# A change to a kernel

A Trainium2 kernel in raw Bass. Each change is traced through the code before it is run; then its result is given, and at the end why.

## The inputs

From the reference program:

~~~python
D_MODEL = 2048
BATCH = 1
SEQ = 256
DEPTH = 1
DEC_BATCH = 8
DEC_SEQ = 8
PAST_LEN = 2048
PAGE_SIZE = 128
ATT_HEADS = 8
HEAD_DIM = 128
D_ATT = ATT_HEADS * HEAD_DIM
D_CONV = D_MODEL - D_ATT
CONV_WIDTH = 3
DIL_PAIRS = ((128, 1), (512, 4), (2048, 16))
ATT_WINDOW = max(w for w, _ in DIL_PAIRS)
BAND_BLOCK = 128
ROPE_THETA = 10000.0
PEER_HEADS = 8
N_SUBKEYS = 128
N_EXPERTS = N_SUBKEYS * N_SUBKEYS
PEER_KEY_DIM = 256
PEER_TOPK = 16
PEER_TOKEN_BLOCK = 128
PLE_DIM = 256
DEEPNORM_ALPHA = (2.0 * DEPTH) ** 0.25
DEEPNORM_BETA = (8.0 * DEPTH) ** -0.25
LN_EPS = 1e-5
kernel_name = "hymba_dilated_conv_peer_decoder_step"
_drawn_inputs = setup_inputs
def setup_inputs(seed: int = 0) -> dict:
    key = jax.random.key(seed)
    ks = jax.random.split(key, 24)
    nrm = lambda k, shape, s: jax.random.normal(k, shape, jnp.float32) * s
    n_buf = min(ATT_WINDOW, PAST_LEN)
    d_in = 3 * D_ATT + 3 * D_CONV
    return {
        "x_prompt": nrm(ks[0], (BATCH, SEQ, D_MODEL), 1.0),
        "x_sample": nrm(ks[1], (DEC_BATCH, DEC_SEQ, D_MODEL), 1.0),
        "state_attn_k": nrm(ks[2], (DEPTH, DEC_BATCH, n_buf, ATT_HEADS, HEAD_DIM), 1.0),
        "state_attn_v": nrm(ks[3], (DEPTH, DEC_BATCH, n_buf, ATT_HEADS, HEAD_DIM), 1.0),
        "state_conv": nrm(ks[4], (DEPTH, DEC_BATCH, CONV_WIDTH - 1, D_CONV), 1.0),
        "p_prompt": nrm(ks[5], (DEPTH, BATCH, SEQ, PLE_DIM), 1.0),
        "p_sample": nrm(ks[6], (DEPTH, DEC_BATCH, DEC_SEQ, PLE_DIM), 1.0),
        "w_in": nrm(ks[7], (DEPTH, D_MODEL, d_in), D_MODEL ** -0.5),
        "w_conv": nrm(ks[8], (DEPTH, CONV_WIDTH, D_CONV), CONV_WIDTH ** -0.5),
        "w_out": nrm(ks[9], (DEPTH, D_MODEL, D_MODEL), D_MODEL ** -0.5 * DEEPNORM_BETA),
        "ln1_g": 1.0 + nrm(ks[10], (DEPTH, D_MODEL), 0.01),
        "ln1_b": nrm(ks[11], (DEPTH, D_MODEL), 0.01),
        "peer_wq": nrm(ks[12], (DEPTH, D_MODEL, PEER_HEADS * PEER_KEY_DIM), D_MODEL ** -0.5),
        "peer_subkeys": nrm(ks[13], (DEPTH, 2, N_SUBKEYS, PEER_KEY_DIM // 2), (PEER_KEY_DIM // 2) ** -0.5),
        "peer_u": nrm(ks[14], (DEPTH, N_EXPERTS, D_MODEL), D_MODEL ** -0.5),
        "peer_v": nrm(ks[15], (DEPTH, N_EXPERTS, D_MODEL), DEEPNORM_BETA),
        "ln2_g": 1.0 + nrm(ks[16], (DEPTH, D_MODEL), 0.01),
        "ln2_b": nrm(ks[17], (DEPTH, D_MODEL), 0.01),
        "ple_gate": nrm(ks[18], (DEPTH, D_MODEL, D_MODEL), D_MODEL ** -0.5),
        "ple_proj": nrm(ks[19], (DEPTH, PLE_DIM, D_MODEL), PLE_DIM ** -0.5),
    }
def setup_inputs(seed=0):
    import zlib
    import numpy as np
    out = dict(_drawn_inputs(seed))
    spreads = {}
    factors = {}
    for name, (base, spread) in spreads.items():
        noise = np.random.default_rng([zlib.crc32(name.encode()), seed]).standard_normal(out[name].shape)
        drawn = base * np.exp(spread * noise) if base else spread * noise
        out[name] = __import__('jax').numpy.asarray(drawn.astype(out[name].dtype))
    for name, factor in factors.items():
        out[name] = (out[name] * factor).astype(out[name].dtype)
    return out
~~~

## The kernel

This version passes the check below. Parts that the changes do not touch are left out, as marked.

~~~python
import concourse.bass as bass
from concourse import mybir
from contextlib import ExitStack
D = 2048
HEADS, DH = 8, 128
DA = HEADS * DH
DC = D - DA
TP, NB, NS = 256, 8, 8
TS = NB * NS
N = TS + TP
PAST = 2048
KT = D // 128
# ... lines 13 to 15 left out
TILES = [(0, TS), (TS, 128), (TS + 128, 128)]
PH, NK, TOPK = 8, 128, 16
# ... lines 18 to 27 left out
PARTS, OLD_P = 5, 3
# ... lines 29 to 35 left out
NSLOT = 6
DSLOT = 3
PAIRS = PH * TOPK
PE_ROWS = tuple(7 * i + 1 for i in range(18))
VEC_ROWS = [(1, j) for j in range(PAIRS) if j not in PE_ROWS] + [(2, j) for j in range(PAIRS)]
R1, NPE = PAIRS - len(PE_ROWS), len(PE_ROWS)
HALF = D // 2
EG = 4
# ... lines 44 to 49 stand in the diff
OUT_BANKS = ((0, 1, 4, 5), (2, 3, 6, 7))
T_LAST = [(t, g, OUT_BANKS[t // 2][g]) for t in range(3) for g in range(4)]
BUILD_BANKS = (2, 3, 6, 7)
# ... lines 53 to 59 stand in the diff
    f32, f32r, bf16, u32, i32 = (mybir.dt.float32, mybir.dt.float32r, mybir.dt.bfloat16,
                                 mybir.dt.uint32, mybir.dt.int32)
# ... lines 62 to 64 left out
    ds = bass.ds
    KB = 1024
# ... lines 67 to 75 left out
    ovp = o_vp.rearrange("a b (t p) h d -> p (a b t) (h d)", p=128)
    wiew = lambda w: w.rearrange("a (k p) e -> p (a k) e", p=128)
# ... lines 78 to 83 stand in the diff
    used = []
    def at(name, shape, dt, off):
        used.append(name)
        return nc.alloc_sbuf_tensor_at(name, shape, dt, offset=BASE + off)
# ... lines 88 to 91 left out
    sc0 = at("decode_peer_scores", [128, NF // 2, NK], f32, 40 * KB)
    sc0b = at("decode_peer_scores_kept", [128, NF // 2, NK], f32, 76 * KB)
# ... lines 94 to 102 left out
    gm = at("gate_matrix", [128, 2 * 128, NK], f32, 0)
# ... lines 104 to 121 left out
    xt = at("x_tokens", [128, 3, D], f32, 128 * KB)
# ... lines 123 to 130 left out
    dec = at("decode_T", [128, KT, 2 * TS], f32r, 108 * KB)
    thi = at("act_T_hi", [128, KT, N], f32r, 152 * KB)
    tlo = at("act_T_lo", [128, KT, N], f32r, 172 * KB)
    ring = [at(f"expert_rows{i}", [128, D], f32, (152 if i < DSLOT else 96 - 24) * KB + i * 8 * KB) for i in range(NSLOT)]
    xd2 = at("decode_out_tokens", [128, D], f32, 152 * KB)
# ... lines 136 to 142 stand in the diff
    emov = at("one_hot_first_gated", [128, 2, EG, NK], f32, 176 * KB)
    esta = at("one_hot_second", [128, 2, EG, NK], f32, 180 * KB)
    emov_l = at("one_hot_first_late", [128, 2, EG, NK], f32, 184 * KB)
    esta_l = at("one_hot_second_late", [128, 2, EG, NK], f32, 188 * KB)
# ... lines 147 to 192 left out
    ident = small("identity", [128, 128], f32, 4)
# ... lines 194 to 203 left out
    shared = off[0]
# ... lines 205 to 217 left out
    off[0] = shared
    idx_p = small("experts", [128, 2, PAIRS], u32, 4)
    idx_d = small("experts_decode", [128, 64], u32, 4)
    gates = small("gates", [128, 3, 128], f32, 4)
    hdot = small("dots", [128, 3, 128], f32, 4)
    eT = small("expert_parts_T", [128, 2, 2, 128], f32, 4)
    aT = small("expert_weights_T", [128, 2, 128], f32, 4)
# ... lines 225 to 230 stand in the diff
        PS = ctx.enter_context(nc.psum_tensor("psum", [128, 8, 512], f32))
        sem = lambda name: ctx.enter_context(nc.semaphore(name))
# ... lines 233 to 235 left out
        w_hi_ready, w_lo_ready, w_used = sem("w_hi_ready"), sem("w_lo_ready"), sem("w_used")
# ... lines 237 to 248 left out
        kv_in = [sem(f"cache_part_slot{i}_in") for i in range(KVS)]
# ... lines 250 to 263 left out
        u_in = [sem(f"row_slot{i}_in") for i in range(NSLOT)]
        d_in = [sem(f"decode_row_slot{i}_in") for i in range(DSLOT)]
        p_in = [sem(f"transposed_row_slot{i}_in") for i in range(2)]
        pt_ps, pt_ok, pd_mm, pd_rd = (sem("row_block_T_psum"), sem("row_block_T_copied"), sem("row_products"),
# ... lines 268 to 270 left out
        a_ok, aT_ps, aT_ok = sem("weights_ready"), sem("weights_T"), sem("weights_T_copied")
# ... lines 272 to 278 stand in the diff
        v_raw = [sem(f"v_slot{i}_in") for i in range(RL)]
        ah_ok, al_ok, vh_ok = sem("gate_hi_ready"), sem("gate_lo_ready"), sem("v_hi_ready")
# ... lines 281 to 292 left out
        def T_part(use, t, g, low):
            k4, (c0, r) = slice(4 * g, 4 * g + 4), TILES[t]
            if t == 0 and use != 1:
                return (dec2 if use == 2 else dec)[:, k4, TS * low:TS * (low + 1)]
# ... lines 297 to 302 stand in the diff
        deep = lambda g: g >= OPEN
# ... lines 304 to 326 left out
        def _(sp):
            copied = [0]
            def copies(count):
                n = (PAST - NS) * DA // 128
                for _ in range(count):
                    i = copied[0]
                    copied[0] += 1
                    src, dst = ((kst, oks), (vst, ovs))[i // 8 % 2]
# ... lines 335 to 346 left out
            sp.dma_start(ident[:, :], c_ident).then_inc(xd_in, 16)
            sp.dma_start(xt[0:TS, 0, :], xs_v).then_inc(xd_in, 16)
            load_piece(w_in, 0, 0, 0)
            sp.dma_start(xt[:, 1:3, :], xp_v).then_inc(x_in, 16)
            load_piece(w_in, 1, 1, 1)
            sp.dma_start(crow[:, :], st_c.rearrange("a b j d -> (a b j) d")).then_inc(c_in, 16)
            sp.dma_start(subn[:, :, :], subkeys.rearrange("a q k c -> k (a q) c")).then_inc(c_in, 16)
            for dst, src in ((cosb, c_cos), (sinb, c_sin), (mp_add, c_mp_add), (mp_mul, c_mp_mul),
                             (ms_add, c_ms_add), (ms_mul, c_ms_mul), (mc_add, c_mc_add),
                             (mc_mul, c_mc_mul), (iota, c_iota)):
                sp.dma_start(dst[...], src).then_inc(c2_in, 16)
# ... lines 358 to 362 left out
            def load_part(n):
# ... lines 364 to 366 left out
                src = k_parts[b * PARTS + i] if i < PARTS else v_parts[b * PARTS + i - PARTS]
                sp.dma_start(kv[n % KVS][:, :], src).then_inc(kv_in[n % KVS], 16)
# ... lines 369 to 416 left out
            sp.dma_start(xt[:, 1:3, :], xp_v).then_inc(x_in, 16)
            sp.dma_start(xt[0:TS, 0, :], xs_v).then_inc(x_in, 16)
# ... lines 419 to 435 left out
            sp.dma_start(xt[TS:128, 0, :], xt[0:TS, 0, :]).then_inc(pack_in, 16)
            for h in range(2):
                sp.dma_start(xb[64 * h:64 * h + 64, :], xt[64:128, 2, :]).then_inc(xb_in, 16)
            sp.wait_ge(tp_done, 24)
            sp.wait_ge(xb_in, 32)
            sp.dma_start(xt[64:128, 2, :], xt[0:64, 2, :]).then_inc(xa_in, 16)
            sp.wait_ge(w_lo_ready, 80)
            sp.dma_start(plew[:, :, :], wple_v).then_inc(ple_in, 16)
            sp.wait_ge(w_used, 80)
            sp.dma_start(pnat[:, 1:3, :], pp_v).then_inc(ple_in, 16)
            sp.dma_start(pnat[0:TS, 0, :], ps_v).then_inc(ple_in, 16)
# ... lines 447 to 452 stand in the diff
                    sp.wait_ge(x_acc, 1)
# ... lines 454 to 459 left out
                if m == 4:
# ... lines 461 to 466 stand in the diff
                    sp.dma_start(xd2[0:TS, :], ydec[TS:128, :]).then_inc(fold_in, 16)
                    sp.dma_start(ln2[:, 0, :], ln2_g.rearrange("a d -> (a d)").partition_broadcast(128)).then_inc(ln2_in, 16)
                    sp.dma_start(ln2[:, 1, :], ln2_b.rearrange("a d -> (a d)").partition_broadcast(128)).then_inc(ln2_in, 16)
            sp.wait_ge(al_ok, NK)
            for k in range(2):
                load_piece(w_gate, k, 80 + k, k, W_GATE)
            sp.dma_start(pleo[:, 1:3, :], yp_v).then_inc(ple_back, 16)
            sp.dma_start(pleo[0:TS, 0, :], ys_v).then_inc(ple_back, 16)
            for c in range(4):
                load_chunk(w_gate, c, 80 + c * PPC, 2 if c == 0 else 0, (2, 2, 1, 1) if c == 0 else (1, 1, 0, 0), W_GATE)
# ... lines 477 to 485 left out
        def _(pool):
            def low(pc, slot, bufs):
                pool.wait_ge(w_hi_ready, pc + 1)
                r_, h_, l_ = (b[:, slot, :, :] for b in bufs)
                nc.gpsimd.tensor_tensor(l_, r_, h_.bitcast(f32), ALU.subtract).then_inc(w_lo_ready, 1)
            def lows(first, count, bufs=W_MAIN):
# ... lines 492 to 507 stand in the diff
                    pe_row(1)
                if n % 6 == 4 and 2 <= (n + 2) // 6 < NPE:
                    pe_row((n + 2) // 6)
                pool.wait_ge(idx_ok, j // (2 * TOPK) + 1 if t == 1 else 5)
                if n == NSLOT - DSLOT:
                    pool.wait_ge(w_used, 80)
# ... lines 514 to 520 stand in the diff
                else:
                    pool.wait_ge(d_free, i - DSLOT + 1)
                pool.indirect_dma_start(ring[i % DSLOT][:, :], None, u_tab if i < 64 else v_tab,
                                        bass.IndirectOffsetOnAxis(idx_d[:, i % 64:i % 64 + 1], 0)).then_inc(d_in[i % DSLOT], 16)
            pool.wait_ge(pack_rd, 1)
            for i in range(DSLOT):
                decode_row(i)
            for m in range(PIECES):
                if m in DECODE_AT and DECODE_AT[m] + DSLOT < 128:
# ... lines 530 to 534 left out
        def _(act):
            A = nc.scalar.activation
            def hi(pc, slot, bufs=W_MAIN):
                act.wait_ge(w_in_s[slot], (pc - slot) * 8 + 16)
                if not (isinstance(pc, int) and pc < 2):
                    act.wait_ge(w_used, pc - 1)
                A(bufs[1][:, slot, :, :], bufs[0][:, slot, :, :], ACT.Copy).then_inc(w_hi_ready, 1)
# ... lines 542 to 545 left out
            def transposed_hi(use, first=0, last=12):
                for n in range(first, last):
                    t, g, bank = T_ROUNDS[use][0][n]
                    c0, r = TILES[t]
                    act.wait_ge(tp_done, use * 12 + n + 1)
                    A(T_part(use, t, g, 0),
                      PS[:, bank, :].rearrange("p (a c) -> p a c", a=4)[:, :, 0:r], ACT.Copy).then_inc(th_ready, 1)
# ... lines 553 to 556 left out
            A(zbuf[:, :, Z0:ZW].rearrange("p f (b j) -> p f b j", b=NB)[:, :, :, 0:2],
              PS[:, 4, 0:128].rearrange("p (f b j) -> p f b j", f=8, b=NB), ACT.Copy).then_inc(small_ok, 1)
            act.wait_ge(small_T, 2)
            A(subT[:, :, :], PS[:, 5, 0:256].rearrange("p (a c) -> p a c", a=2), ACT.Copy).then_inc(small_ok, 1)
# ... lines 561 to 563 left out
            A(tlo[:, :, 0:TS], dec[:, :, TS:2 * TS].bitcast(f32), ACT.Copy).then_inc(dec_T, 1)
            his(2, 24)
            for j in range(16):
                act.wait_ge(qk_T, j + 1)
                A((qs, ks)[j % 2][:, j // 2, :], PS[:, 2 + j % 6, 0:TS], ACT.Copy)
                A((qp, kp)[j % 2][:, j // 2, :], PS[:, 2 + j % 6, TS:N], ACT.Copy).then_inc(qk_ok, 1)
# ... lines 570 to 575 left out
            for h in range(HEADS):
# ... lines 577 to 580 left out
                A(ppt[:, e, :, :].rearrange("p a c -> p (a c)"), PS[:, 2 + e, 0:384], ACT.Copy).then_inc(s_pok, 1)
# ... lines 582 to 584 left out
            def prob_copies(b):
                act.wait_ge(d_pT, b + 1)
                A(pta[:, :, :].rearrange("p a c -> p (a c)"), PS[:, 0, 0:OLD_T * 64], ACT.Copy).then_inc(d_pok, 1)
                A(ptb[:, :, :].rearrange("p a c -> p (a c)"), PS[:, 1, 0:256], ACT.Copy)
                A(ptc[:, :], PS[0:TS, 1, 256:320], ACT.Copy).then_inc(d_pok, 1)
# ... lines 590 to 632 left out
            def score_copy(n):
# ... lines 634 to 637 left out
                dst = sc0[:, 4 * g:4 * g + 4, :] if t == 0 else psc1[:, g % 2, :, :] if t == 1 else psc2[:, g, :, :]
                A(dst.rearrange("p a c -> p (a c)"), PS[:, bank, :], ACT.Copy).then_inc(sc_ok, 1)
            def query_copies(c):
                act.wait_ge(w_used, 64 + 4 * (c + 1))
# ... lines 642 to 660 left out
            def dots_gelu(n, t, c0, w):
                act.wait_ge(dots, n + 1)
                A(hdot[:, t, c0:c0 + w], hdot[:, t, c0:c0 + w], ACT.Gelu).then_inc(gelu_ok, 1)
            def parts_copy(n):
                act.wait_ge(eT_ps, n + 1)
                A(eT[:, n, :, :].rearrange("p a c -> p (a c)"), PS[:, n, 0:256], ACT.Copy).then_inc(eT_ok, 1)
            def weights_copy(n):
                act.wait_ge(aT_ps, n + 1)
                if n == 0:
                    A(aT[:, 0, :], PS[:, 2, 0:128], ACT.Copy).then_inc(aT_ok, 1)
                else:
                    A(aT[:, 1, 64 * (n - 1):64 * n], PS[:, (3, 6)[n - 1], 0:64], ACT.Copy).then_inc(aT_ok, 1)
            links = [0]
            def one_hots(g):
                n, c0 = g // (GROUPS // 2), EG * (g % (GROUPS // 2))
                if g >= 2:
                    act.wait_ge(ab_mm, hots_free(g))
                else:
                    act.wait_ge(u_free, R1)
                    act.wait_ge(pd_mm, NPE)
# ... lines 681 to 684 left out
                m.then_inc(act_step, 1)
                links[0] += 1
                act.wait_ge(act_step, links[0])
                v = seconds(g).rearrange("p a c -> p (a c)")
                A(v, v, ACT.Relu, bias=1.0, scale=-1.0).then_inc(es_a, 1)
                if first_act(g):
                    for j in range(EG):
                        m = A(emov[:, g % 2, j, :], iota[:, :], ACT.Abs, bias=eT[:, n, 0, c0 + j:c0 + j + 1], scale=-1.0)
                    m.then_inc(act_step, 1)
                    links[0] += 1
                    act.wait_ge(act_step, links[0])
                    v = emov[:, g % 2, :, :].rearrange("p a c -> p (a c)")
                    A(v, v, ACT.Relu, bias=1.0, scale=-1.0).then_inc(act_step, 1)
                    links[0] += 1
                    act.wait_ge(act_step, links[0])
# ... lines 700 to 702 left out
            def build_copy(g):
                act.wait_ge(ab_mm, g + 1)
                A(gm[:, EG * g:EG * g + EG, :].rearrange("p a c -> p (a c)"), PS[:, build_bank(g), :], ACT.Copy).then_inc(ev_a, 1)
            def ple_T_copy(t):
                c0, r = TILES[t]
                act.wait_ge(pT_psum, t + 1)
                A(pT[:, :, c0:c0 + r], PS[:, 6 + t % 2, 0:256].rearrange("p (a c) -> p a c", a=2)[:, :, 0:r], ACT.Copy).then_inc(pT_ok, 1)
            def ple_copy(n):
# ... lines 711 to 713 left out
                A(ples[0:r, t, c * CW:(c + 1) * CW], PS[0:r, 6 + n % 2, :], ACT.Copy).then_inc(ple_ok, 1)
            def scale_tokens(t):
                if t == 1:
                    A(xt[:, 1, :], xt[:, 1, :], ACT.Copy, scale=ALPHA).then_inc(x_sc, 1)
                    return
                act.wait_ge(xb_in, 32)
                A(xt[0:64, 2, :], xt[0:64, 2, :], ACT.Copy, scale=ALPHA)
# ... lines 721 to 738 stand in the diff
                    parts_copy(0)
                if i == 8:
# ... lines 741 to 744 left out
            act.wait_ge(eT_ok, 2)
# ... lines 746 to 752 stand in the diff
                if g + 1 < GROUPS // 2:
# ... lines 754 to 776 left out
            for m in range(PIECES):
                k = m // 2
                if m == GELU_AT:
                    dots_gelu(3, 0, 0, 64)
# ... lines 781 to 787 stand in the diff
                if m == 0:
                    act.wait_ge(u_free, len(VEC_ROWS))
                A(vhi[m % HS][:, :], vrl[m % RL][:, :], ACT.Copy).then_inc(vh_ok, 1)
# ... lines 791 to 798 left out
            def sigmoids(c, bank):
                act.wait_ge(w_used, c * PPC + 84)
                if not (isinstance(c, int) and c == 0):
                    act.wait_ge(fin_ok, c)
                A(gsig[0:TS, 0, :], PS[0:TS, bank, :], ACT.Copy).then_inc(gsum_a, 1)
# ... lines 804 to 813 left out
        def _(dve):
            V = nc.vector
            step = [0]
            def link(ins, base=None):
                step[0] += 1
                ins.then_inc(dstep, 1)
                dve.wait_ge(dstep, step[0] if base is None else base + step[0])
            def transposed_lo(use, first=0, last=12):
                for n in range(first, last):
                    t, g, bank = T_ROUNDS[use][0][n]
                    c0, r = TILES[t]
                    dve.wait_ge(th_ready, use * 12 + n + 1)
                    V.tensor_tensor(T_part(use, t, g, 1),
                                    PS[:, bank, :].rearrange("p (a c) -> p a c", a=4)[:, :, 0:r],
                                    T_part(use, t, g, 0).bitcast(f32), ALU.subtract).then_inc(tl_ready, 1)
            def prompt_out(h):
                dve.wait_ge(s_pv, h + 1)
                V.tensor_scalar(att[:, h, TS:N], PS[:, 4 + h % 2, 0:TP], 1.0, None, ALU.mult).then_inc(s_po, 1)
            V.memset(zbuf[:, :, 0:2], 0.0).then_inc(z_pad, 1)
            transposed_lo(0)
            def token_copies(c):
                dve.wait_ge(w_used, 4 * (c + 1))
# ... lines 836 to 840 left out
                V.tensor_tensor(qkv_s[:, cc], qkv_s[:, cc], PS[TS:128, 4 * (c % 2), :], ALU.add).then_inc(acc_free, 1)
            def rope(t):
                r = TILES[t][1]
                hd = 2 * HEADS
                src = (qkv_s[:, 0:2 * DA] if t == 0 else qkv_p[:, t - 1, 0:2 * DA]).rearrange("p (h d) -> p h d", h=hd)
# ... lines 846 to 865 left out
            def u_copies(c):
                dve.wait_ge(w_used, 4 * (c + 1))
# ... lines 868 to 1144 left out
            def experts(n, t):
# ... lines 1146 to 1148 left out
                V.tensor_tensor(g, tops[:, 0:hn, :], tops[:, 0:hn, 0:1].broadcast_to([128, hn, TOPK]),
                                ALU.subtract).then_inc(g_sub, 1)
# ... lines 1151 to 1166 left out
            def select(t, c):
# ... lines 1168 to 1175 left out
                if t == 1:
                    V.memset(mx[:, 2:3], 0.0).then_inc(ch_ok, 1)
                    e1, e2 = (esel_p[:, 0, q, 2 * c:2 * c + 2, :].rearrange("p h k -> p (h k)") for q in range(2))
                    V.scalar_tensor_tensor(out=idx_p[:, 0, 2 * TOPK * c:2 * TOPK * (c + 1)], in0=e1, scalar=float(NK), in1=e2,
                                           op0=ALU.mult, op1=ALU.add).then_inc(idx_ok, 1)
# ... lines 1181 to 1186 left out
            def prompt_dot(t, j):
                n = VEC_ROWS.index((t, j))
                g = ring[slot_of(n)][:, :]
                dve.wait_ge(u_in[slot_of(n)], 16 * (n // NSLOT + 1))
                if (t, j) == (2, 0):
                    dve.wait_ge(xa_in, 16)
                tokens = xb[:, :] if t == 2 and j >= 64 else xt[:, t, :]
                V.scalar_tensor_tensor(out=g, in0=g, scalar=1.0, in1=tokens, op0=ALU.mult, op1=ALU.mult,
                                       accum_out=hdot[:, t, j:j + 1]).then_inc(u_free, 1)
            def pe_dot(i):
                j = PE_ROWS[i]
                dve.wait_ge(pd_mm, i + 1)
                if i > 0:
# ... lines 1200 to 1207 stand in the diff
                c0 = EG * (g - GROUPS // 2)
                dve.wait_ge(aT_ok, 3)
                dve.wait_ge(ab_mm, hots_free(g))
                for j in range(EG):
                    c = c0 + j
                    m = V.tensor_scalar(firsts(g)[:, j, :], iota[:, :], eT[:, 1, 0, c:c + 1], aT[:, 1, c:c + 1], ALU.is_equal, ALU.mult)
                m.then_inc(em_ok, 1)
                if not second_act(g):
                    V.tensor_tensor(seconds(g), iota[:, :].unsqueeze(1).broadcast_to([128, EG, NK]),
                                    eT[:, 1, 1, c0:c0 + EG].unsqueeze(2).broadcast_to([128, EG, NK]),
# ... lines 1218 to 1223 left out
                             40: lambda: top_select(*decode_sel, 0), 48: lambda: top_select(*decode_sel, 1),
                             54: lambda: experts(2, 0), 72: lambda: weigh(1, 2, 0, 64), 80: lambda: gate_sums(2, 0)}}
# ... lines 1226 to 1239 stand in the diff
                    if t == 2 and j == 4:
# ... lines 1241 to 1246 stand in the diff
                one_hots(g)
            def decode_op(i):
                g = ring[i % DSLOT][:, :]
                dve.wait_ge(d_in[i % DSLOT], 16 * (i // DSLOT + 1))
                if i < 64:
                    if i == 0:
                        dve.wait_ge(pack_in, 16)
                    V.scalar_tensor_tensor(out=g, in0=g, scalar=1.0, in1=ydec, op0=ALU.mult, op1=ALU.mult,
                                           accum_out=hdot[:, 0, i:i + 1]).then_inc(d_free, 1)
                else:
                    if i == 64:
                        weigh(3, 0, 0, 64)
                        V.tensor_scalar(ydec[0:TS, :], ydec[0:TS, :], ALPHA, None, ALU.mult)
# ... lines 1260 to 1262 left out
                    V.scalar_tensor_tensor(out=ydec, in0=g, scalar=hdot[:, 0, i - 64:i - 63], in1=ydec,
                                           op0=ALU.mult, op1=ALU.add).then_inc(d_free, 1)
# ... lines 1265 to 1270 stand in the diff
                link(m)
            def variance(t):
# ... lines 1273 to 1275 left out
                V.tensor_scalar(vst_[0:r, :], mv2[0:r, t, 1:2], EPS, None, ALU.add).then_inc(var_ok, 1)
# ... lines 1277 to 1288 left out
            def finish(t):
                r = TILES[t][1]
                x = out_tile(t)
                V.scalar_tensor_tensor(out=x, in0=x, scalar=std[0:r, 1:2], in1=ln2[0:r, 1, :],
                                       op0=ALU.mult, op1=ALU.add).then_inc(ln_ok, 1)
            def decode_sums():
                dve.wait_ge(d_free, 128)
                dve.wait_ge(fold_in, 16)
                link(V.tensor_tensor(xd2[0:TS, :], xd2[0:TS, :], ydec[0:TS, :], ALU.add))
# ... lines 1298 to 1304 left out
            for m in range(PIECES):
# ... lines 1306 to 1315 stand in the diff
                    decode_norm[m]()
# ... lines 1317 to 1330 left out
            for c in range(4):
                dve.wait_ge(gsum_a, c + 1)
                V.tensor_tensor(gsig[0:TS, 0, :], gsig[0:TS, 0, :], PS[TS:128, 4 * (c % 2), :], ALU.add).then_inc(gsum_d, 1)
# ... lines 1334 to 1344 left out
        def _(pe):
            MM, TR = nc.tensor.matmul, nc.tensor.transpose
            def transposes(use, first=0, last=12):
                plan, again = T_ROUNDS[use]
                for n in range(first, last):
# ... lines 1350 to 1353 left out
                    for j in range(4):
                        src = out_tile(t) if use == 2 else xt[0:r, t, :]
# ... lines 1356 to 1363 left out
            def token_piece(pc, k, bank, bufs=W_MAIN, tiles=(0, 1, 2)):
# ... lines 1365 to 1368 left out
                for kk in range(KP):
                    q = k * KP + kk
                    for t in tiles:
                        c0, r = TILES[t][0] - base, TILES[t][1]
# ... lines 1373 to 1378 left out
                if 2 in tiles:
                    m.then_inc(w_used, 1)
                return m
            def feature_piece(pc, k, bank):
# ... lines 1383 to 1390 left out
                m.then_inc(w_used, 1)
# ... lines 1392 to 1418 left out
            for j in range(16):
# ... lines 1420 to 1422 left out
                for t in range(3):
                    c0, r = TILES[t]
                    src = qkv_s[:, col:col + DH] if t == 0 else qkv_p[:, t - 1, col:col + DH]
# ... lines 1426 to 1559 left out
            def peer_scores(n):
                t, g, bank = SCORES[n]
                c0, r = TILES[t]
# ... lines 1563 to 1590 left out
            def part_transposes(n):
                pe.wait_ge(e_ok, n + 1)
                src = head_values(n + 1)[1]
                for q in range(2):
# ... lines 1595 to 1597 left out
                    for a in range(2):
                        for half in range(2):
                            c0 = q * 128 + a * 64
# ... lines 1601 to 1604 left out
            def weight_transposes(n):
                pe.wait_ge(a_ok, n + 1)
                if n == 0:
                    TR(PS[:, 2, 0:128], hdot[:, 1, :], ident[:, :]).then_inc(aT_ps, 1)
# ... lines 1609 to 1619 left out
            def build(g):
# ... lines 1621 to 1630 left out
                    evacuated(g - back)
                for j in range(EG):
# ... lines 1633 to 1640 stand in the diff
                    src = prow[i % 2][:, :]
                    if q == 0:
# ... lines 1643 to 1661 stand in the diff
                if t == 2:
                    pe.wait_ge(pT_ok, 1)
                for q in range(2):
                    m = TR(PS[:, 6 + t % 2, q * 128:q * 128 + r], pnat[0:r, t, q * 128:(q + 1) * 128], ident[0:r, 0:r])
                m.then_inc(pT_psum, 1)
            pe.wait_ge(pT_ok, 3)
            for n in range(12):
                c, t = divmod(n, 3)
                c0, r = TILES[t]
                if n >= 2:
                    pe.wait_ge(ple_ok, n - 1)
                for q in range(2):
                    m = MM(PS[0:r, 6 + n % 2, :], pT[:, q, c0:c0 + r], plew[:, q, c * CW:(c + 1) * CW],
# ... lines 1675 to 1683 stand in the diff
                row_block_T(i, 2)
                row_block_dot(i, 1)
# ... lines 1686 to 1691 stand in the diff
                    part_transposes(1)
            weight_transposes(0)
# ... lines 1694 to 1699 stand in the diff
            pe.wait_ge(ev_a, GROUPS // 2)
            weight_transposes(1)
# ... lines 1702 to 1716 left out
            for m in range(PIECES):
                k, h = m // 2, m % 2
                if h == 0:
                    pe.wait_ge(al_ok, k + 1)
# ... lines 1721 to 1786 left out
def kernel(**inputs):
# ... lines 1788 to 1793 left out
    def give(name, a):
        a = _np.ascontiguousarray(a)
        arrays[name] = a
        args.append(nc.dram_tensor(name, a.shape, _mybir.dt.from_np(a.dtype), kind="ExternalInput").ap())
    def pieces(w):
        w = _np.asarray(w).reshape(PPC, KP, 128, -1, CW)
        return w.transpose(3, 0, 2, 1, 4).reshape(-1, 128, KP * CW)
    def cache_parts():
        k, v = (_np.asarray(inputs[n]).reshape(NB, PAST, HEADS, DH) for n in ("state_attn_k", "state_attn_v"))
        old = [a[:, :OLD].reshape(NB, GA, 16, HEADS, DH)[:, :, :RA] for a in (k, v)]
        last = [a[:, OLD:].reshape(NB, GB, RB, HEADS, DH) for a in (k, v)]
        k, v = (_np.concatenate([x.transpose(0, 2, 1, 3, 4).reshape(NB, -1, HEADS, DH) for x in (o, l)], 1)
                for o, l in zip(old, last))
# ... lines 1807 to 1817 stand in the diff
    for i, a in enumerate(consts):
        give(f"const_{i}", a)
    for i, shape in enumerate(_OUTS):
        args.append(nc.dram_tensor(f"out_{i}", shape, _mybir.dt.float32, kind="ExternalOutput").ap())
# ... lines 1822 to 1824 left out
~~~

## The check

Each version is built for the chip and then run in the instruction-level simulator with its race detector on. The run must end, and the outputs must be finite and agree with the reference within bounds. A version can fail by a data race, a semaphore race, a deadlock, NaN or inf, wrong values, a read of memory that it has not written, or a refusal by the build. The simulator fills memory that was never written with NaN and refuses most reads of bytes that still belong to an earlier tile.

## Change 1, to the kernel above

~~~diff
--- before.py
+++ after.py
@@ -44,6 +44,10 @@
 GROUPS = 2 * 128 // EG
 OPEN = GROUPS * 3 // 4
 PIECES = 2 * NK
+KD, KS = 14, 8
+K0 = NK - KD
+KEPT = K0 * 128 - 1
+PE_DOT_AT = {min(6 * i + 10, 109): i for i in range(len(PE_ROWS))}
 RL, HS, ST = 5, 3, 3
 T_ALL = [(t, g, (4 * t + g) % 8) for t in range(3) for g in range(4)]
 T_MID = [(t, g, g + (4 if t == 2 else 0)) for t in range(3) for g in range(4)]
@@ -53,7 +57,7 @@
 SCORES = [(t, g, 4 * (g % 2) + t - 1) for g in range(4) for t in (1, 2)] + [(0, g, g) for g in range(2)]
 T_ROUNDS = [(T_ALL, 8), (T_MID, 4), (T_LAST, 4)]
 def decoder_step(nc, x_p, x_s, st_k, st_v, k_parts, v_parts, st_c, p_p, p_s, w_in, w_conv, w_out, ln1_g, ln1_b,
-                 wq, subkeys, peer_u, peer_v, ln2_g, ln2_b, w_gate, w_ple,
+                 wq, subkeys, peer_u, peer_u_T, peer_v, ln2_g, ln2_b, w_gate, w_ple,
                  c_ident, c_cos, c_sin, c_mp_add, c_mp_mul, c_ms_add, c_ms_mul, c_mc_add, c_mc_mul,
                  c_iota,
                  y_p, y_s, o_kp, o_vp, o_cp, o_ks, o_vs, o_cs):
@@ -78,6 +82,7 @@
     wple_v = wiew(w_ple)
     u_tab = peer_u.rearrange("a n d -> (a n) d")
     v_tab = peer_v.rearrange("a n d -> (a n) d")
+    gelu_tab = nc.dram_tensor("gelu_products", [128, KD, 2 * 128], f32, kind="Internal").ap()
     yp_v = y_p.rearrange("a (t p) d -> p (a t) d", p=128)
     ys_v = y_s.rearrange("b s d -> (b s) d")
     BASE = 16512
@@ -136,7 +141,10 @@
     xt2 = at("prompt_out_tokens", [128, 2, D], f32, 0)
     prow = [at(f"transposed_expert_rows{i}", [128, D], f32, a * KB) for i, a in enumerate((72, 184))]
     rowT = at("expert_rows_T", [128, KT, 128], f32, 176 * KB)
-    tokT = at("prompt_tokens_T", [128, KT, 128], f32, 64 * KB)
+    tokT = at("prompt_tokens_T", [128, KT, 2 * 128], f32, 0)
+    ut = [at(f"expert_block_T{i}", [128, KT, 128], f32, (16 + 8 * i) * KB) for i in range(2)]
+    gelu_a = at("gelu_products_first", [128, KS, 2 * 128], f32, 32 * KB)
+    gelu_b = at("gelu_products_last", [128, KD - KS, 2 * 128], f32, 64 * KB)
     xb = at("second_half_tokens", [128, D], f32, 120 * KB)
     diag = at("dot_diagonal", [128, 128], f32, 80 * KB)
     esum = at("gate_sums", [128, PH, 2], f32, 54 * KB)
@@ -225,6 +233,11 @@
     ghs = small("gate_matrix_hi", [128, ST, 2 * 128], f32r, 4)
     gls = small("gate_matrix_lo", [128, ST, 2 * 128], f32r, 4)
     assert BASE + off[0] <= 229344, off[0]
+    at_eT, at_hs = shared + 1024 + 256 + 1536 + 1536, shared + 1024 + 256 + 1536 + 1536 + 2048 + 1024
+    gbuf = at("gelu_of_key", [128, 3, 2 * 128], f32, at_eT)
+    is_dense = at("pair_is_dense", [128, 2, 128], u32, at_hs)
+    dense_f = at("pair_is_dense_f", [128, 2, 128], f32, at_hs + KB)
+    zeros = at("zero_dots", [128, 128], f32, at_hs + 2 * KB)
     subn = at("subkeys_rows", [128, 2, 128], f32, 76 * KB + 512)
     ctx = ExitStack()
     with ctx:
@@ -272,7 +285,10 @@
         em_ok, es_a, es_d = sem("one_hot_first_ready"), sem("one_hot_second_act"), sem("one_hot_second_dve")
         em_a = sem("one_hot_first_act")
         ab_mm, ev_a = sem("gate_matrix_psum"), sem("gate_matrix_act")
-        act_step = sem("act_step")
+        act_step, ring_set = sem("act_step"), sem("row_slots_set")
+        ut_in = [sem("expert_block_slot0_in"), sem("expert_block_slot1_in")]
+        hd_mm, h_ok, h_out = sem("block_products"), sem("gelu_products_ready"), sem("gelu_products_written")
+        gk_in, gk_ok = [sem(f"gelu_of_key_slot{i}_in") for i in range(3)], sem("gate_times_gelu")
         x_sc, x_acc = sem("x_scaled"), sem("x_in_sums")
         xb_in, xa_in = sem("second_half_twice"), sem("first_half_twice")
         ple_out, ple_back = sem("ple_written"), sem("ple_read_back")
@@ -297,6 +313,7 @@
             if use == 2:
                 return (thi2, tlo2)[low][:, k4, c0 - TS:c0 - TS + r]
             return (thi, tlo)[low][:, k4, c0:c0 + r]
+        weights_of = lambda k: gbuf[:, (k - K0) % 3, :] if k >= K0 else gm[:, :, k]
         slot_of = lambda n: (n + DSLOT) % NSLOT
         W_MAIN, W_GATE = (raw, whi, wlo), (graw, ghi, glo)
         ydec = xt[:, 0, :]
@@ -447,6 +464,15 @@
             sp.wait_ge(ple_ok, 12)
             sp.dma_start(yp_v, ples[:, 1:3, :]).then_inc(ple_out, 16)
             sp.dma_start(ys_v, ples[0:TS, 0, :]).then_inc(ple_out, 16)
+            sp.wait_ge(ple_out, 32)
+            for i in range(KD):
+                if i >= 2:
+                    sp.wait_ge(hd_mm, i - 1)
+                sp.dma_start(ut[i % 2][:, :, :].rearrange("p c s -> p (c s)"), peer_u_T[i]).then_inc(ut_in[i % 2], 16)
+            sp.wait_ge(h_ok, KS)
+            sp.dma_start(gelu_tab[:, 0:KS, :], gelu_a[:, :, :]).then_inc(h_out, 16)
+            sp.wait_ge(h_ok, KD)
+            sp.dma_start(gelu_tab[:, KS:KD, :], gelu_b[:, :, :]).then_inc(h_out, 16)
             v_rows = v_tab.rearrange("(k p) (h c) -> p k h c", p=128, h=2)
             for m in range(PIECES):
                 if m == 0:
@@ -461,6 +487,13 @@
                     sp.wait_ge(x_acc, 3)
                 if m >= RL:
                     sp.wait_ge(vd_used, m - RL + 1)
+                if m == 2 * K0:
+                    sp.wait_ge(h_out, 32)
+                if m % 2 == 0 and m >= 2 * K0:
+                    i = m // 2 - K0
+                    if i >= 3:
+                        sp.wait_ge(al_ok, K0 + i - 2)
+                    sp.dma_start(gbuf[:, i % 3, :], gelu_tab[:, i, :]).then_inc(gk_in[i % 3], 16)
                 sp.dma_start(vrl[m % RL][:, :], v_rows[:, m // 2, m % 2, :]).then_inc(v_raw[m % RL], 16)
                 if m == FOLD_AT:
                     sp.wait_ge(d_free, 128)
@@ -492,16 +525,22 @@
                 with pool.Fori(0, count // 2) as i:
                     for slot in range(2):
                         low(i * 2 + (first + slot), slot, bufs)
-            lows(0, 80)
+            lows(0, 66)
+            pool.wait_ge(w_used, 64)
+            for i in range(DSLOT, NSLOT):
+                nc.gpsimd.memset(ring[i][:, :], 0.0).then_inc(ring_set, 1)
+            lows(66, 14)
+            pool.wait_ge(ring_set, NSLOT - DSLOT)
             def pe_row(i):
                 j = PE_ROWS[i]
                 pool.wait_ge(idx_ok, j // (2 * TOPK) + 1)
                 if i < 2:
                     pool.wait_ge(sc_ok, 10)
                 else:
-                    pool.wait_ge(pt_ps, 4 * i)
+                    pool.wait_ge(pt_ps, 4 * i + 4)
                 pool.indirect_dma_start(prow[i % 2][:, :], None, u_tab,
-                                        bass.IndirectOffsetOnAxis(idx_p[:, 0, j:j + 1], 0)).then_inc(p_in[i % 2], 16)
+                                        bass.IndirectOffsetOnAxis(idx_p[:, 0, j:j + 1], 0),
+                                        bounds_check=KEPT, oob_is_err=False).then_inc(p_in[i % 2], 16)
             for n, (t, j) in enumerate(VEC_ROWS):
                 if n == NSLOT:
                     pe_row(0)
@@ -514,7 +553,8 @@
                 if n >= NSLOT:
                     pool.wait_ge(u_free, n - NSLOT + 1)
                 pool.indirect_dma_start(ring[slot_of(n)][:, :], None, u_tab,
-                                        bass.IndirectOffsetOnAxis(idx_p[:, t - 1, j:j + 1], 0)).then_inc(u_in[slot_of(n)], 16)
+                                        bass.IndirectOffsetOnAxis(idx_p[:, t - 1, j:j + 1], 0),
+                                        bounds_check=KEPT, oob_is_err=False).then_inc(u_in[slot_of(n)], 16)
             def decode_row(i):
                 if i < DSLOT:
                     pool.wait_ge(u_free, max(n for n in range(len(VEC_ROWS)) if slot_of(n) == i) + 1)
@@ -721,18 +761,26 @@
                 A(xt[64:128, 2, :], xb[64:128, :], ACT.Copy, scale=ALPHA).then_inc(x_sc, 1)
             def row_T_copies(i):
                 for q in range(4):
-                    act.wait_ge(pt_ps, 4 * i + q + 5)
+                    act.wait_ge(pt_ps, 4 * i + q + 9)
                     if q == 0 and i > 0:
                         act.wait_ge(pd_mm, i)
-                    dst = (tokT if i < 0 else rowT)[:, 4 * q:4 * q + 4, :]
-                    A(dst.rearrange("p a c -> p (a c)"), PS[:, 4 + q % 2, :], ACT.Copy).then_inc(pt_ok, 1)
-            row_T_copies(-1)
+                    dst = rowT[:, 4 * q:4 * q + 4, :] if i >= 0 else tokT[:, 4 * q:4 * q + 4, 128 * (i + 2):128 * (i + 3)]
+                    A(dst, PS[:, 4 + q % 2, :].rearrange("p (a c) -> p a c", a=4), ACT.Copy).then_inc(pt_ok, 1)
+            def gelu_product(i):
+                if i == 0:
+                    act.wait_ge(ple_out, 32)
+                act.wait_ge(hd_mm, i + 1)
+                A(gelu_a[:, i, :] if i < KS else gelu_b[:, i - KS, :], PS[:, 6 + i % 2, 0:256], ACT.Gelu).then_inc(h_ok, 1)
             for t in range(3):
                 ple_T_copy(t)
             for n in range(12):
                 ple_copy(n)
+            row_T_copies(-2)
+            row_T_copies(-1)
             for i in range(NPE):
                 row_T_copies(i)
+                if 1 <= i <= KD:
+                    gelu_product(i - 1)
                 if i == 1:
                     gate_exp(0, 1)
                 if i == 3:
@@ -746,7 +794,7 @@
             weights_copy(0)
             scale_tokens(1)
             act.wait_ge(aT_ok, 1)
-            act.wait_ge(ple_out, 32)
+            act.wait_ge(h_out, 32)
             one_hots(0)
             A(sc0b[:, :, :], sc0[:, :, :], ACT.Copy).then_inc(sc_kept, 1)
             for g in range(GROUPS // 2):
@@ -781,7 +829,9 @@
                 if m % 2 == 0:
                     if k >= ST:
                         act.wait_ge(vd_used, 2 * (k - ST) + 2)
-                    A(ghs[:, k % ST, :], gm[:, :, k], ACT.Copy).then_inc(ah_ok, 1)
+                    if k >= K0:
+                        act.wait_ge(gk_ok, k - K0 + 1)
+                    A(ghs[:, k % ST, :], weights_of(k), ACT.Copy).then_inc(ah_ok, 1)
                 if m >= HS:
                     act.wait_ge(vd_used, m - HS + 1)
                 act.wait_ge(v_raw[m % RL], 16 * (m // RL + 1))
@@ -1200,8 +1250,16 @@
                     dve.wait_ge(pd_rd, i)
                 V.scalar_tensor_tensor(out=diag[:, :], in0=PS[:, 2 + i % 2, 0:128], scalar=1.0, in1=ident[:, :], op0=ALU.mult,
                                        op1=ALU.mult, accum_out=hdot[:, 1, j:j + 1]).then_inc(pd_rd, 1)
+            def dense_pairs(t):
+                V.tensor_scalar(is_dense[:, t - 1, :], idx_p[:, t - 1, :], float(KEPT), None, ALU.is_gt)
+                V.memset(zeros[:, :], 0.0)
+                link(V.tensor_scalar(dense_f[:, t - 1, :], idx_p[:, t - 1, :], float(KEPT), None, ALU.is_gt))
+            def clear_dense(t, c0, w):
+                V.copy_predicated(hdot[:, t, c0:c0 + w], is_dense[:, t - 1, c0:c0 + w], zeros[:, 0:w])
             def weigh(n, t, c0, w):
                 dve.wait_ge(gelu_ok, n + 1)
+                if t > 0:
+                    link(V.tensor_tensor(hdot[:, t, c0:c0 + w], hdot[:, t, c0:c0 + w], dense_f[:, t - 1, c0:c0 + w], ALU.add))
                 link(V.tensor_tensor(hdot[:, t, c0:c0 + w], hdot[:, t, c0:c0 + w], gates[:, t, c0:c0 + w], ALU.mult))
                 V.memset(mx[:, 2:3], 0.0).then_inc(a_ok, 1)
             def one_hots(g):
@@ -1226,14 +1284,19 @@
             for t in (1, 2):
                 for j, row in enumerate(r for r in VEC_ROWS if r[0] == t):
                     prompt_dot(*row)
-                    if t == 1 and j % 6 == 0 and 1 <= j // 6 <= NPE:
-                        pe_dot(j // 6 - 1)
+                    if t == 1 and j in PE_DOT_AT:
+                        pe_dot(PE_DOT_AT[j])
+                    if j == (40, 12)[t - 1]:
+                        dense_pairs(t)
+                    if t == 2 and j == 15:
+                        dve.wait_ge(h_out, 32)
                     if j in after_dot[t]:
                         after_dot[t][j]()
                     if t == 2 and j == 80:
                         V.memset(mx[:, 1:2], 0.0).then_inc(pack_rd, 1)
                     if t == 2 and j == 63:
                         dve.wait_ge(u_free, R1 + 64)
+                        clear_dense(2, 0, 64)
                         V.memset(mx[:, 3:4], 0.0).then_inc(dots, 1)
                     if t == 2 and j == 7:
                         dve.wait_ge(sc_kept, 1)
@@ -1241,6 +1304,7 @@
                         weigh(0, 1, 0, 128)
                 dve.wait_ge(u_free, R1 if t == 1 else len(VEC_ROWS))
                 dve.wait_ge(pd_rd, NPE)
+                clear_dense(t, 0 if t == 1 else 64, 128 if t == 1 else 64)
                 V.memset(mx[:, 3:4], 0.0).then_inc(dots, 1)
             weigh(2, 2, 64, 64)
             for g in range(OPEN, GROUPS):
@@ -1265,6 +1329,10 @@
                 if i == 63:
                     dve.wait_ge(d_free, 64)
                     V.memset(mx[:, 3:4], 0.0).then_inc(dots, 1)
+            def gate_times_gelu(k):
+                i = k - K0
+                dve.wait_ge(gk_in[i % 3], 16 * (i // 3 + 1))
+                V.tensor_tensor(gbuf[:, i % 3, :], gm[:, :, k], gbuf[:, i % 3, :], ALU.mult).then_inc(gk_ok, 1)
             def moments(t, parts):
                 for c in range(4):
                     m = V.bn_stats(bst[0:TILES[t][1], t, c, :], parts[c])
@@ -1306,10 +1374,12 @@
                 k = m // 2
                 if m % 2 == 0:
                     dve.wait_ge(ah_ok, k + 1)
-                    V.tensor_tensor(gls[:, k % ST, :], gm[:, :, k], ghs[:, k % ST, :].bitcast(f32), ALU.subtract).then_inc(al_ok, 1)
+                    V.tensor_tensor(gls[:, k % ST, :], weights_of(k), ghs[:, k % ST, :].bitcast(f32), ALU.subtract).then_inc(al_ok, 1)
                 dve.wait_ge(vh_ok, m + 1)
                 V.tensor_tensor(vlo[m % RL][:, :], vrl[m % RL][:, :],
                                 vhi[m % HS][:, :].bitcast(f32), ALU.subtract).then_inc(vl_d, 1)
+                if m % 2 == 1 and (m + 3) // 2 in range(K0, NK):
+                    gate_times_gelu((m + 3) // 2)
                 if m in DECODE_AT:
                     decode_op(DECODE_AT[m])
                 if m in decode_norm:
@@ -1633,8 +1703,8 @@
                     m = MM(PS[:, build_bank(g), j * NK:(j + 1) * NK], seconds(g)[:, j, :], firsts(g)[:, j, :], start=True, stop=True)
                 m.then_inc(ab_mm, 1)
             def row_block_T(i, q):
-                if q >= 2:
-                    pe.wait_ge(pt_ok, 4 * i + q + 3)
+                if q >= 2 or i == -1:
+                    pe.wait_ge(pt_ok, 4 * i + q + 7)
                 if i < 0:
                     src = xt[:, 1, :]
                 else:
@@ -1643,19 +1713,29 @@
                         pe.wait_ge(p_in[i % 2], 16 * (i // 2 + 1))
                 for j in range(4):
                     f = 4 * q + j
-                    m = TR(PS[:, 4 + q % 2, j * 128:(j + 1) * 128], src[:, f * 128:(f + 1) * 128], ident[:, :])
+                    ff = slice(f * 128, (f + 1) * 128)
+                    if i == -1:
+                        TR(PS[:, 4 + q % 2, j * 128:j * 128 + 64], xt[0:64, 2, ff], ident[0:64, 0:64])
+                        m = TR(PS[:, 4 + q % 2, j * 128 + 64:(j + 1) * 128], xb[0:64, ff], ident[0:64, 0:64])
+                    else:
+                        m = TR(PS[:, 4 + q % 2, j * 128:(j + 1) * 128], src[:, ff], ident[:, :])
                 m.then_inc(pt_ps, 1)
             def row_block_dot(i, q):
-                pe.wait_ge(pt_ok, 4 * i + q + 5)
+                pe.wait_ge(pt_ok, 4 * i + q + 9)
                 if q == 0 and i >= 2:
                     pe.wait_ge(pd_rd, i - 1)
                 for j in range(4):
                     f = 4 * q + j
-                    m = MM(PS[:, 2 + i % 2, 0:128], rowT[:, f, :], tokT[:, f, :], start=(f == 0), stop=(f == KT - 1))
+                    m = MM(PS[:, 2 + i % 2, 0:128], rowT[:, f, :], tokT[:, f, 0:128], start=(f == 0), stop=(f == KT - 1))
                 if q == 3:
                     m.then_inc(pd_mm, 1)
-            for q in range(4):
-                row_block_T(-1, q)
+            def block_product(i):
+                pe.wait_ge(ut_in[i % 2], 16 * (i // 2 + 1))
+                if i >= 2:
+                    pe.wait_ge(h_ok, i - 1)
+                for f in range(KT):
+                    m = MM(PS[:, 6 + i % 2, 0:256], ut[i % 2][:, f, :], tokT[:, f, :], start=(f == 0), stop=(f == KT - 1))
+                m.then_inc(hd_mm, 1)
             pe.wait_ge(ple_in, 48)
             for t in range(3):
                 r = TILES[t][1]
@@ -1675,9 +1755,13 @@
                            start=(q == 0), stop=(q == 1))
                 m.then_inc(ple_ps, 1)
             pe.wait_ge(ple_ok, 12)
+            pe.wait_ge(xb_in, 32)
+            for i in (-2, -1):
+                for q in range(4):
+                    row_block_T(i, q)
             for i in range(NPE):
                 if i == 0:
-                    pe.wait_ge(pt_ok, 4)
+                    pe.wait_ge(pt_ok, 8)
                 row_block_T(i, 0)
                 row_block_T(i, 1)
                 row_block_dot(i, 0)
@@ -1686,6 +1770,8 @@
                 row_block_T(i, 3)
                 row_block_dot(i, 2)
                 row_block_dot(i, 3)
+                if 1 <= i <= KD:
+                    block_product(i - 1)
                 if i == 3:
                     part_transposes(0)
                 if i == 11:
@@ -1694,6 +1780,7 @@
             pe.wait_ge(eT_ok, 2)
             pe.wait_ge(x_sc, 1)
             add_tokens(1, range(4)).then_inc(x_acc, 1)
+            pe.wait_ge(h_ok, KD)
             pe.wait_ge(aT_ok, 1)
             for g in range(GROUPS // 2):
                 build(g)
@@ -1807,11 +1894,16 @@
         k_parts = k.reshape(NB, PARTS, 256, HEADS, DH).transpose(0, 1, 4, 3, 2)
         v_parts = v.reshape(NB, PARTS, 2, 128, DA).transpose(0, 1, 3, 2, 4)
         return ("k_parts", k_parts.reshape(NB * PARTS, 128, -1)), ("v_parts", v_parts.reshape(NB * PARTS, 128, -1))
+    def blocks_T(u):
+        u = _np.asarray(u).reshape(NK, 128, KT, 128)[K0:]
+        return u.transpose(0, 3, 2, 1).reshape(KD, 128, -1)
     for name in _INS:
         if name == "state_conv":
             for part, a in cache_parts():
                 give(f"in_{part}", a)
         give(f"in_{name}", pieces(inputs[name]) if name in ("w_in", "w_out", "peer_wq", "ple_gate") else inputs[name])
+        if name == "peer_u":
+            give("in_peer_u_T", blocks_T(inputs[name]))
     cos, sin = _rope_tables()
     consts = [_np.eye(128, dtype=_np.float32), cos, sin, *_masks(),
               _np.tile(_np.arange(NK, dtype=_np.float32), (128, 1))]
~~~

### Trace

1. The diff in its order.
 - Constants: `KD`=14, `KS`=8, `K0`=114, `KEPT`=14591, `PE_DOT_AT`. New argument `peer_u_T` and DRAM `gelu_tab`.
 - SBUF: `tokT` moves to 0 and doubles; new `ut`, `gelu_a`, `gelu_b`; aliases `gbuf`, `is_dense`, `dense_f`, `zeros`.
 - Ten semaphores (`ring_set`, `ut_in` ×2, `hd_mm`, `h_ok`, `h_out`, `gk_in` ×3, `gk_ok`); `weights_of`.
 - SP: loads of `ut`, writes and reads of `gelu_tab`.
 - Pool: `lows` split around three memsets; bounded gathers; `pt_ps` wait shifted.
 - ACT: `row_T_copies` shifted, `gelu_product`, waits on `h_out` and `gk_ok`.
 - DVE: `pe_dot` schedule, `dense_pairs`, `clear_dense`, `weigh`, `gate_times_gelu`.
 - PE: two token transposes after PLE, `block_product` in banks 6 and 7, a wait on `h_ok`. Host: `blocks_T`.

2. Space. `tokT` is 16·256·4 = 16 KiB at 0; `ut` fills 16 to 32 KiB; `gelu_a` 32 to 40; `gelu_b` 64 to 70. `sc0` starts at 40, `prow[0]` at 72. All lie under `gm` (0 to 128 KiB). From `shared`: `idx_p` 1024, `idx_d` 256, `gates` 1536, `hdot` 1536, then `eT` 2048 and `aT` 1024. `gbuf` is 3072 bytes, exactly `eT` plus `aT`. `ghs` comes next; the dense tiles use 2560 of its 3072 bytes. The aliases land where intended.

3. Does `gm` overwrite the new tiles too early? ACT does `act.wait_ge(h_out, 32)` before `one_hots(0)` and any `build_copy`. `h_out` 32 needs both stores, hence `h_ok` 14, hence `hd_mm` 14, so `tokT` and `ut` have been read; `pd_mm` NPE covers the row dots. Closed.

4. Transpose counts. Rounds -2 and -1 add 8 to `pt_ps`. `4 * i + q + 9` gives 1 for (-2,0), 9 for (0,0): right. `row_block_T(-1,0)` waits `pt_ok` 3, the copy of (-2,2), last in bank 4; (-1,1) waits 4. For (i,2), 4i+9 is the copy of (i,0). Row 0 waits 8. `pe_row(i)` waits 4i+4 = 8+4(i-1), all transposes of row i-2 that last used the slot. The counts hold.

5. Token columns. `tokT` 0:128 is `xt[:,1]`; 128:192 is `xt[0:64,2]`, 192:256 `xb[0:64]`, a copy of tokens 64 to 127. PE waits `xb_in` 32. The `xa_in` copy writes only partitions 64 to 127, which are not read here. Order matches the natural token order of tile 2.

6. Can the row loop deadlock? `PE_DOT_AT` keys are 10, 16, ..., 106, 109: 18 distinct, all below 110. Pool reaches `pe_row(i)` at n=6i-2 and needs row i-1 transposed, which needs `pd_rd` i-2, so `pe_dot(i-3)` at j=6i-8; gathers up to 6i-3 are issued. For i=17: j=94 against n=100. `block_product(i)` needs `ut_in` (SP, behind `ple_out` 32, behind ACT's copies that come earlier) and `h_ok` i-1, which ACT issues one row earlier. ACT and PE both put PLE first, then the two token rounds. No cycle.

7. Banks 6 and 7. PLE last uses them; PE waits `ple_ok` 12. Product i waits `h_ok` i-1, the read of product i-2. `build` uses 2, 3, 6, 7, and PE waits `h_ok` KD first. The start flag clears a whole bank's `has_written` bits, not its data, on the quadrants that the matmul writes, per the Trainium skill's PSUM page, and only one group is open in each bank. Closed.

8. Slot semaphores. `ut_in[i%2]` is reloaded after `hd_mm` i-1, whose product had met its wait. `h_out` is awaited only at 32. Reload of `gbuf` slot i waits `al_ok` K0+i-2, the subtraction of i-3, itself after ACT's `ghs` read.

9. The end of the loop. DVE runs `gate_times_gelu(114)` at m=225. SP issues its load at m=228, after `vd_used` 224, all pieces before 224: already fed. For 117, DVE is at m=231; SP at m=234 needs `vd_used` 230 and `al_ok` 115, given at m=228. ACT at m=2k needs `gk_ok` from DVE at 2k-3, which needs `vh_ok` 2k-2 and `gk_in` of its slot. Key 127 falls at m=251; m=253 gives 128, excluded. Runs to the end.

10. Skipped rows. An index above 14591 leaves the slot as it was. Slots 3 to 5 are memset, and Pool waits `ring_set` 3 before gathers; slots 0 to 2 hold `thi` and `tlo` (152 to 192 KiB), `prow[1]` `tlo`. `prow[0]` at 72 KiB has earlier owners in lines left out. In-place products of stale rows stay finite over some 40 trips. A bad dot touches only its own partition's element, and `clear_dense` replaces it before the gelu.

11. Does the memset hit live data? It follows `w_used` 64, after the output projection, so `dec` at 108 KiB (first round) is dead. What else lies at 96 to 120 KiB between there and the first gather is in lines left out; nothing printed conflicts.

12. Values. `dense_pairs(1)` at j=40 reads all of `idx_p[:,0,:]`. PE is held at `part_transposes(0)` after row 3 until the experts of tile 1 are signalled, and `pe_dot(4)` stands at j=34, so selection precedes; `u_in` waits order DVE behind its own dots six rows back. Dense dots become 0, gelu 0, plus `dense_f` 1, times the gate: the bare gate. `gm[second, token, k]` is then multiplied by gelu of `peer_u_T` block k, laid out [d, chunk, second]; the product is [second, token]. Same axes.

13. DVE's same-engine reads. `link` waits on the last of three ops; ACT's chain in `one_hots` signals only its last op likewise, and the Trainium skill's PSUM page calls the VectorE queue strict FIFO. `dots` is signalled after `clear_dense` on the same queue. `ghs` overwrites the dense tiles only after `aT_ok` 3, hence the last `weigh` that reads them. Operand partitions all start at 0; the mask is u32.

14. Weighing: every count and wait printed closes. The riskiest access is the Pool memset of slots 3 to 5, closed by `pool.wait_ge(w_used, 64)` as far as the lines show; next the stale `prow[0]` bytes, whose dots `clear_dense` replaces if they are finite. The forecast is a pass, with the unseen tenants of those bytes as the remaining doubt.

Verdict before the run: it passes the check (chance of passing: 69 in 100).

### Result

The version passed the check. It also gave the right result on a Trainium2 chip.

## Why change 1 passed

A near version produced NaN or inf:

~~~text
NonfiniteError: expert_rows4_105 has 7168 nan elements, 2.734375%
~~~

From that version to this one:

~~~diff
--- before.py
+++ after.py
@@ -286,5 +286,5 @@
         em_a = sem("one_hot_first_act")
         ab_mm, ev_a = sem("gate_matrix_psum"), sem("gate_matrix_act")
-        act_step = sem("act_step")
+        act_step, ring_set = sem("act_step"), sem("row_slots_set")
         ut_in = [sem("expert_block_slot0_in"), sem("expert_block_slot1_in")]
         hd_mm, h_ok, h_out = sem("block_products"), sem("gelu_products_ready"), sem("gelu_products_written")
@@ -526,5 +526,10 @@
                     for slot in range(2):
                         low(i * 2 + (first + slot), slot, bufs)
-            lows(0, 80)
+            lows(0, 66)
+            pool.wait_ge(w_used, 64)
+            for i in range(DSLOT, NSLOT):
+                nc.gpsimd.memset(ring[i][:, :], 0.0).then_inc(ring_set, 1)
+            lows(66, 14)
+            pool.wait_ge(ring_set, NSLOT - DSLOT)
             def pe_row(i):
                 j = PE_ROWS[i]
~~~

The change lets the gathers skip rows: `bounds_check=KEPT, oob_is_err=False` leaves a partition of the slot unwritten when its index exceeds 14591. `prompt_dot` still multiplies that whole slot by the tokens, in place, so it reads whatever bytes were there before.

Slots 0 to 2 (152 to 176 KiB) lie over `thi` and part of `tlo`, which held finite numbers. Of slots 3 to 5 (96 to 120 KiB), slot 4 does not have that cover in full. `expert_rows4` spans 104 to 112 KiB, and `dec`, from 108 KiB, reaches only its upper half.

The protection is `nc.gpsimd.memset(ring[i][:, :], 0.0)` over `range(DSLOT, NSLOT)`, placed after `pool.wait_ge(w_used, 64)` and followed by `pool.wait_ge(ring_set, NSLOT - DSLOT)` before any gather. A skipped partition then starts at zero.

The near version has `lows(0, 80)` and no memset. Its message names `expert_rows4` with 7168 NaN elements, 2.734375% of 128 × 2048. That equals seven rows of 1024 elements, so likely seven skipped partitions with half a slot never written; the message does not give the rows. The checker's NaN fill, stated in the check, decides the case.

The finite dots of skipped pairs are replaced afterwards by `clear_dense`, before the gelu, so the outputs stay right.

The trace in hindsight. The forecast was right. Step 10 decided it: skipped rows leave slot bytes, and the memset with its wait makes slots 3 to 5 finite.

Step 6 is false in "needs row i-1 transposed, which needs `pd_rd` i-2, so `pe_dot(i-3)` at j=6i-8". The wait 4i+4 = 8+4(i-1) covers rows up to i-2, as step 4 says. Row i-2 is held by `pd_rd` i-3, that is `pe_dot(i-4)` at j=6i-14; for i=17 this is j=88 against n=100, not 94. The margin is larger, and no cycle remains. The same step's "which ACT issues one row earlier" is off by one: `block_product(i)` stands in PE's row i+1, and `h_ok` i-1 comes from `gelu_product(i-2)` in ACT's row i-1, two rows earlier.

Step 11 left the tenants of 96 to 120 KiB open, and step 10 those of `prow[0]`; step 12 leans on the unprinted signal of `part_transposes`. The pass settles these for the simulator, and the right result on the chip agrees.

To carry over. When a gather gains a bounds check that skips rows, check for each destination slot what its bytes held before the first gather, since a later full-slot read takes the skipped partitions too.
